# A change to a kernel

A Trainium2 kernel in raw Bass. Each change is traced through the code before it is run; then its result is given, and at the end why.

## The inputs

From the reference program:

~~~python
D_MODEL = 1024
BATCH = 1
SEQ = 1024
DEPTH = 1
HEAD_DIM = 64
BLOCK = 128
WINDOW = 128
A_Q_HEADS = 8
A_KV_HEADS = 2
A_GROUP = A_Q_HEADS // A_KV_HEADS
B_HEADS = 8
N_BRANCHES = 2
ROPE_THETA = 10000.0
RMS_EPS = 1e-6
_ffn_raw = (8 * D_MODEL + 2) // 3
D_FF = ((_ffn_raw + 255) // 256) * 256
A_Q_W = A_Q_HEADS * HEAD_DIM
A_KV_W = A_KV_HEADS * HEAD_DIM
B_W = B_HEADS * HEAD_DIM
GATE_W = N_BRANCHES * D_MODEL
IN_SPLITS = [A_Q_W, A_KV_W, A_KV_W, B_W, B_W, B_W, B_HEADS, GATE_W]
IN_OFFSETS = list(np.cumsum(IN_SPLITS)[:-1])
IN_W = int(sum(IN_SPLITS))
N_ADA = 6
kernel_name = "hybrid_swa_sink_fox_gated_block"
_drawn_inputs = setup_inputs
def setup_inputs(seed: int = 0) -> dict:
    key = jax.random.key(seed)
    ks = jax.random.split(key, 20)
    f32 = jnp.float32
    nrm = lambda k, shape, s: jax.random.normal(k, shape, f32) * s
    x = nrm(ks[0], (BATCH, SEQ, D_MODEL), 1.0)
    c = nrm(ks[1], (BATCH, D_MODEL), 1.0)
    positions = jnp.broadcast_to(jnp.arange(SEQ, dtype=jnp.int32), (BATCH, SEQ))
    w_ada = nrm(ks[2], (DEPTH, D_MODEL, N_ADA * D_MODEL), 0.5 * D_MODEL ** -0.5)
    b_ada = nrm(ks[3], (DEPTH, N_ADA * D_MODEL), 0.01)
    g_pre_mix = 1.0 + nrm(ks[4], (DEPTH, D_MODEL), 0.05)
    g_post_mix = 1.0 + nrm(ks[5], (DEPTH, D_MODEL), 0.05)
    w_in = nrm(ks[6], (DEPTH, D_MODEL, IN_W), D_MODEL ** -0.5)
    b_f = 1.0 + nrm(ks[7], (DEPTH, B_HEADS), 0.1)
    sinks = nrm(ks[8], (DEPTH, A_Q_HEADS), 0.5)
    w_branch_a = nrm(ks[9], (DEPTH, A_Q_W, D_MODEL), A_Q_W ** -0.5)
    w_branch_b = nrm(ks[10], (DEPTH, B_W, D_MODEL), B_W ** -0.5)
    w_out = nrm(ks[11], (DEPTH, D_MODEL, D_MODEL), D_MODEL ** -0.5)
    g_pre_ffn = 1.0 + nrm(ks[12], (DEPTH, D_MODEL), 0.05)
    g_post_ffn = 1.0 + nrm(ks[13], (DEPTH, D_MODEL), 0.05)
    w_ffn_in = nrm(ks[14], (DEPTH, D_MODEL, 2 * D_FF), D_MODEL ** -0.5)
    w_ffn_out = nrm(ks[15], (DEPTH, D_FF, D_MODEL), D_FF ** -0.5)
    return {"x": x, "c": c, "positions": positions, "w_ada": w_ada, "b_ada": b_ada,
            "g_pre_mix": g_pre_mix, "g_post_mix": g_post_mix, "w_in": w_in, "b_f": b_f,
            "sinks": sinks, "w_branch_a": w_branch_a, "w_branch_b": w_branch_b,
            "w_out": w_out, "g_pre_ffn": g_pre_ffn, "g_post_ffn": g_post_ffn,
            "w_ffn_in": w_ffn_in, "w_ffn_out": w_ffn_out}
def setup_inputs(seed=0):
    import zlib
    import numpy as np
    out = dict(_drawn_inputs(seed))
    spreads = {}
    factors = {'b_ada': 3.299, 'b_f': 4.09, 'sinks': 8.0, 'g_post_ffn': 2.702}
    for name, (base, spread) in spreads.items():
        noise = np.random.default_rng([zlib.crc32(name.encode()), seed]).standard_normal(out[name].shape)
        drawn = base * np.exp(spread * noise) if base else spread * noise
        out[name] = __import__('jax').numpy.asarray(drawn.astype(out[name].dtype))
    for name, factor in factors.items():
        out[name] = (out[name] * factor).astype(out[name].dtype)
    return out
~~~

## The kernel

This version passes the check below. Parts that the changes do not touch are left out, as marked.

~~~python
from contextlib import ExitStack
import math
import concourse.bass as bass
from concourse import mybir
F32 = mybir.dt.float32
F32R = mybir.dt.float32r
BF16 = mybir.dt.bfloat16
I32 = mybir.dt.int32
ALU = mybir.AluOpType
ACT = mybir.ActivationFunctionType
P = 128
HALF = 64
NT = 512
EPS = 1e-6
BIG = 3.0e38
MASKED = -1.0e30
ROUND = 1.5 * 2.0 ** 23
TURN = (6.28125, 0.0019350051879882812, 3.019813448190689e-07, 1.0253376273028358e-11)
PI_BELOW = 3.1415925
BR_BANK = (4, 5, 6, 3)
TERMS = ((0, 0), (0, 1), (1, 0))
def hybrid_layer(nc, x, c, positions, w_ada, b_ada, g_pre_mix, g_post_mix, w_in, b_f, sinks,
                 w_branch_a, w_branch_b, w_out, g_pre_ffn, g_post_ffn, w_ffn_in, w_ffn_out,
                 inv_freq, out):
    S, D = x.shape[1], x.shape[2]
    NTOK = S // P
    KD = D // P
    CH = S // NT
    FT = w_ffn_out.shape[1] // P
    DFF = FT * P
    HD = HALF
    A_Q, A_KV, B_H = sinks.shape[1], 2, b_f.shape[1]
    C_QA = 0
    C_KA = C_QA + A_Q * HD
    C_VA = C_KA + A_KV * HD
    C_QB = C_VA + A_KV * HD
    C_KB = C_QB + B_H * HD
    C_VB = C_KB + B_H * HD
    C_F = C_VB + B_H * HD
    C_G = C_F + B_H
    VB_W, VA_W = B_H * HD, A_KV * HD
    WV = VB_W + B_H + VA_W
    SM = 1.0 / math.sqrt(HD)
    assert (S, D, HD, VB_W, A_Q, B_H) == (1024, 1024, 64, 512, 8, 8)
    oT_dram = nc.dram_tensor("oT_dram", (8, P, S), F32, kind="Internal").ap()
    x1_dram = nc.dram_tensor("x1_dram", (NTOK, P, D), F32, kind="Internal").ap()
    ncum_dram = nc.dram_tensor("ncum_dram", (B_H, S), F32, kind="Internal").ap()
    base = (nc.sbuf_base + 63) // 64 * 64
    KB = 1024
    def at(name, off, shape, dt=F32):
        return nc.alloc_sbuf_tensor_at(name, shape, dt, offset=base + off)
    cursor = [0]
    def small(name, shape, dt=F32):
        size = 2 if dt == BF16 else 4
        for n in shape[1:]:
            size *= n
        o = cursor[0]
        cursor[0] += (size + 31) // 32 * 32
        return at(name, o, shape, dt)
# ... lines 60 to 66 left out
    adac = small("adac", [P, 48])
    a_mix = small("a_mix", [P, KD])
    a_ffn = small("a_ffn", [P, KD])
# ... lines 70 to 79 left out
    ssq = small("ssq", [P, 32])
# ... lines 81 to 85 left out
    rms = small("rms", [P, 32])
    rstd = small("rstd", [P, 32])
    P_END = (cursor[0] + 63) // 64 * 64
    H0 = P_END
    W0 = H0 + 64 * KB
    R0 = W0 + 24 * KB
    R_SIZE = nc.sbuf_usable_end - base - R0
    assert R_SIZE >= int(128.5 * KB), R_SIZE
    act_hl = [at(f"act_{s}", H0 + i * 32 * KB, [P, KD, S], F32R) for i, s in enumerate(("hi", "lo"))]
    wraw = at("wraw", W0, [P, 2, KD, P])
    w_hl = [at(f"w_{s}", W0 + (1 + i) * 8 * KB, [P, 2, KD, P], F32R) for i, s in enumerate(("hi", "lo"))]
    CS = 72 * KB + 8 * KD * WV
# ... lines 98 to 126 left out
    adaraw = at("adaraw", R0 + CS - 8 * KB, [P, 2, KD, P])
    ada_acc2 = at("ada_acc2", R0 + CS, [P, 2, P])
    grow = at("grow", R0 + CS, [P, 2, D])
    woraw = at("woraw", R0 + CS + 8 * KB, [P, 2, D])
    xr = at("xr", R0 + 64 * KB, [P, 2, D])
    x1 = at("x1", R0 + 72 * KB, [P, 2, D])
    xn = at("xn", R0 + 80 * KB, [P, 4, D])
    htmp2 = at("htmp2", R0 + 96 * KB, [P, 2, NT])
    junk2 = at("junk2", R0 + 100 * KB, [P, D])
    diag = at("diag", R0 + 96 * KB, [P, 4, P])
    act_ff = at("act_ff", R0, [P, FT, S])
    sl = at("sl", R0 + CS - 8 * KB, [P, 4, NT])
    w2raw = at("w2raw", R0 + 88 * KB, [P, 2, NT])
    w2_hl = [at(f"w2_{s}", R0 + (92 + 4 * i) * KB, [P, 2, NT], F32R) for i, s in enumerate(("hi", "lo"))]
    ah_hl = [at(f"ah_{s}", H0 + 8 * i * KB, [P, 2, S], F32R) for i, s in enumerate(("hi", "lo"))]
    y0 = at("y0", H0 + 16 * KB, [P, NTOK, NT])
    x1r = at("x1r", H0 + 32 * KB, [P, 4, D])
    fin = at("fin", H0 + 48 * KB, [P, 2, D])
    junk3 = at("junk3", H0 + 56 * KB, [P, D])
    PAIRS = 8
    NU = PAIRS * NTOK * 2
    def parts(u):
        return u // 16, (u % 16) // 2, u % 2
    def width(u):
        p, i, _ = parts(u)
        return P * (min(i + 1, 2) if p < 4 else i + 1)
    def first_block(u):
        p, i, _ = parts(u)
        return max(i - 1, 0) if p < 4 else 0
    def scores_slot(u):
        return s_sb[:, u % 3] if u % 3 < 2 else s_sb2[:, :]
    def v_of(u, blk, lo):
        p, _, h = parts(u)
        v = va_hl[:, blk, h] if p < 4 else vb_hl[:, blk, 2 * (p - 4) + h]
        return v[:, 0] if lo else v.rearrange("p a d -> p (a d)")
# ... lines 162 to 176 left out
    chunks = [(0, 0, k_hl, 1, "rope"), (0, 1, k_hl, 1, "rope"), (1, 0, q_hl, 0, "rope"), (1, 1, q_hl, 0, "rope")]
    CUM_STEP = 2
    mm_at = {u: [] for u in range(NU)}
    evac_at = {u: [] for u in range(NU)}
    chunk_bank = [0, 1, 2, 3]
    q_chunk = {0: (2, 3)}
    for p in range(PAIRS - 1):
        if p < 3:
            q_chunk[p + 1] = (len(chunks), len(chunks) + 1)
            for ch in range(CH):
                for s in range(8):
                    mm_at[16 * p + 8 * ch + s].append((len(chunks), 3 * s, 3 * s + 3))
                for part in range(4):
                    evac_at[16 * p + 8 * ch + 8 + part].append((len(chunks), part))
                chunk_bank.append(2 * ((len(chunks) + 1) % 2))
                chunks.append((p + 2, ch, q_hl, (p + 1) % 2, "rope"))
        else:
            q_chunk[p + 1] = (len(chunks) + 2, len(chunks) + 3)
            for j in range(4):
                steps = 4 if p == 3 or j == 0 else 3
                per = 3 * KD // steps
                for s in range(steps):
                    mm_at[16 * p + 4 * j + s].append((len(chunks), per * s, per * s + per))
# ... lines 200 to 202 left out
    N_ROPE = 10
    N_ATT = 13
    N_BR = 3 * KD
    N_FF = N_ATT + N_BR
    N_ADA = 4 * KD
    def h_bank(g):
        return g % 4 if g < 2 * KD else 2 + g % 2
    def y_bank(t):
        return (0, 2, 4, 6, 0, 4, 6, 0)[t]
    with ExitStack() as ctx:
        PS = ctx.enter_context(nc.psum_tensor("PS", [P, 8, NT], F32))
        def sem(name):
            return ctx.enter_context(nc.semaphore(name))
        par_in, bc_in = sem("par_in"), sem("bc_in")
        x_in = [sem("x_in0"), sem("x_in1")]
        ada_in = [sem("ada_in0"), sem("ada_in1")]
        ada2_in = [sem("ada2_in0"), sem("ada2_in1")]
        wv_in = [sem(f"wv_in{k}") for k in range(KD)]
        w_in_s = [sem("w_in_s0"), sem("w_in_s1")]
# ... lines 222 to 226 left out
        xt_ready, h_hi, h_tmp, h_lo = sem("xt_ready"), sem("h_hi"), sem("h_tmp"), sem("h_lo")
        ssq_ok, var_ok, rms_ok, rstd_ok, xn_ok = (sem("ssq_ok"), sem("var_ok"), sem("rms_ok"), sem("rstd_ok"),
                                                  sem("xn_ok"))
# ... lines 230 to 234 left out
        w_hi_ok, w_split = sem("w_hi_ok"), sem("w_split")
# ... lines 236 to 242 left out
        ob_in, ob_hi_ok, ob_split = sem("ob_in"), sem("ob_hi_ok"), sem("ob_split")
        g_ready, g_done = sem("g_ready"), sem("g_done")
        br_ready, br_taken, merged_ok = sem("br_ready"), sem("br_taken"), sem("merged_ok")
        wo_in = [sem("wo_in0"), sem("wo_in1")]
        wo_hi_ok, wo_split, m_hi_ok, m_split = sem("wo_hi_ok"), sem("wo_split"), sem("m_hi_ok"), sem("m_split")
        gcol_ok, diag_ok, grow_ready, grow_ok = sem("gcol_ok"), sem("diag_ok"), sem("grow_ready"), sem("grow_ok")
        xr_in = [sem("xr_in0"), sem("xr_in1")]
        x1_out = [sem("x1_out0"), sem("x1_out1")]
        y_ready, y_sq, y_var, y_rms = sem("y_ready"), sem("y_sq"), sem("y_var"), sem("y_rms")
        y_taken, x1_ok, x1_sq, x1_var, x1_rms, x1_rstd = (sem("y_taken"), sem("x1_ok"), sem("x1_sq"), sem("x1_var"),
                                                          sem("x1_rms"), sem("x1_rstd"))
        ff_ready, silu_ok, ff_ok = sem("ff_ready"), sem("silu_ok"), sem("ff_ok")
        w2_in = [sem("w2_in0"), sem("w2_in1")]
        w2_hi_ok, w2_split = sem("w2_hi_ok"), sem("w2_split")
        ah_hi_ok, ah_split, ah_used = sem("ah_hi_ok"), sem("ah_split"), sem("ah_used")
        z_ready, z_taken, z_sq, z_var, z_rms, fin_ok = (sem("z_ready"), sem("z_taken"), sem("z_sq"), sem("z_var"),
                                                        sem("z_rms"), sem("fin_ok"))
        x1r_in = [sem(f"x1r_in{i}") for i in range(4)]
        done = [sem("done0"), sem("done1")]
        block = ctx.enter_context(nc.Block())
# ... lines 263 to 271 left out
        UNIT = 48
        @block.sync
        def _(sp):
# ... lines 275 to 296 left out
            for n in range(N_ATT):
                if n >= 2:
                    sp.wait_ge(w_split, n - 1)
                if n == 0:
                    sp.dma_start(wraw[:, 0], w_in_v[:, :, C_KA:C_KA + P]).then_inc(w_in_s[0], UNIT)
                elif n < 5:
                    for f, col in enumerate((C_QA + (n - 1) * HD, C_QA + (n + 3) * HD)):
                        sp.dma_start(wraw[:, n % 2, :, f * HD:(f + 1) * HD],
                                     w_in_v[:, :, col:col + HD]).then_inc(w_in_s[n % 2], 16 + 16 * f)
                else:
                    col = (C_KB, C_QB)[(n - 5) % 2] + (n - 5) // 2 * P
                    sp.dma_start(wraw[:, n % 2], w_in_v[:, :, col:col + P]).then_inc(w_in_s[n % 2], UNIT)
                if n > 5 and n % 2 == 0:
                    p = 4 + (n - 5) // 2
                    slot = 1 - p % 2
                    if p == 4:
                        sp.wait_ge(cum_taken, CH)
                        sp.dma_start(ncum_dram, ncum[:, :]).then_inc(cum_out, 16)
                        sp.wait_ge(cum_out, 16)
# ... lines 316 to 322 left out
            with sp.Fori(1, KD // 2 + 1) as it:
                for mm in range(2):
                    col = it * (2 * P) + (mm - 2) * P
                    for j in range(3):
                        n = N_ATT + 3 * mm + j
                        src = w_in_v[:, :, bass.ds(col + (C_G + j * D), P)] if j < 2 else None
                        sp.wait_ge(w_split, it * 6 + (n - 1 - 6))
                        if j < 2:
                            sp.dma_start(wraw[:, n % 2], src)\
                                .then_inc(w_in_s[n % 2], UNIT)
                        else:
                            for f in range(2):
# ... lines 335 to 385 left out
        def _(pool):
            step = [0]
            def link(ins):
                step[0] += 1
                ins.then_inc(pool_step, 1)
                pool.wait_ge(pool_step, step[0])
# ... lines 392 to 411 left out
            def take_wait():
                pool.tensor_tensor(scratch[:, :], ones[:, 0:1], ones[:, 0:1], ALU.mult)
            def split_unit(slot, loads, n, att=False):
                pool.wait_ge(w_in_s[slot], loads)
                if not att:
                    take_wait()
                pool.tensor_copy(w_hl[0][:, slot], wraw[:, slot]).then_inc(w_hi_ok, 1)
                pool.wait_ge(w_hi_ok, n + 1)
                pool.tensor_tensor(w_hl[1][:, slot], wraw[:, slot], w_hl[0][:, slot].bitcast(F32), ALU.subtract)\
                    .then_inc(w_split, 1)
            def split_att(n):
                if n >= 2:
                    pool.wait_ge(proj_ready, 2 * (n - 1))
                split_unit(n % 2, UNIT * (n // 2 + 1), n, att=True)
            def rope_chunk(j):
                n, ch, dst, slot, _ = chunks[j]
                cols = slice(ch * NT, (ch + 1) * NT)
                pool.wait_ge(proj_taken, j + 1)
                pool.tensor_tensor(rope_a[:, :], rope_a[:, :], rope_b[:, :], ALU.add).then_inc(rope_sum, 1)
                pool.wait_ge(rope_sum, j + 1)
                if j >= 4:
                    pool.wait_ge(s_ready, 16 * (n - 2))
                pool.tensor_copy(dst[0][:, slot, cols], rope_a[:, :]).then_inc(rope_hi, 1)
                pool.wait_ge(rope_hi, j + 1)
                pool.tensor_tensor(dst[1][:, slot, cols], rope_a[:, :], dst[0][:, slot, cols].bitcast(F32),
                                   ALU.subtract).then_inc(rope_done, 1)
            split_att(0)
            split_att(1)
# ... lines 440 to 443 left out
            for n in range(7, N_ATT):
                split_att(n)
            pool.wait_ge(proj_ready, len(chunks))
            with pool.Fori(0, KD // 2) as it:
                for mm in range(2):
# ... lines 449 to 451 left out
                            pool.wait_ge(g_ready, it * 8 + (4 * mm + 4))
                        elif r == 1:
                            pool.wait_ge(br_ready, it * 8 + (4 * mm + 4))
                        else:
                            pool.wait_ge(g_ready, it * 8 + (4 * mm + 6))
                        split_unit(n % 2, it * (3 * UNIT) + UNIT * (n // 2 + 1), it * 6 + n)
            for n, last_use in ((N_FF, g_ready), (N_FF + 1, br_ready)):
                pool.wait_ge(last_use, 4 + 4 * KD)
                split_unit(n % 2, UNIT * (n // 2 + 1), n)
            for t in range(NTOK):
                if t >= 4:
                    pool.wait_ge(xt_ready, 3 * KD)
                pool.wait_ge(x1_rstd, t + 1)
                pool.tensor_scalar(xn[:, t % 4], x1[:, t % 2], rstd[:, 16 + t:17 + t], None, ALU.mult).then_inc(xn_ok, 1)
            with pool.Fori(0, FT - 1) as it:
                for j in range(2):
                    n = N_FF + 2 + j
                    pool.wait_ge(ff_ready, it * 4 + (2 * j + 2))
                    split_unit(n % 2, it * UNIT + UNIT * (n // 2 + 1), it * 2 + n)
            for half in range(2):
                with pool.Fori(0, FT // 2) as it:
                    for j in range(2):
                        i0 = FT * half + j
                        pool.wait_ge(w2_in[j], it * 16 + 16 * (FT // 2 * half + 1))
                        pool.wait_ge(ah_used, it * 2 + (i0 + 1))
                        take_wait()
# ... lines 478 to 482 left out
        def _(act):
            def norm_rows(half):
                act.wait_ge(x_in[half], 64)
                for t in range(4 * half, 4 * half + 4):
                    nc.scalar.activation(junk[:, :], xin[:, t], ACT.Square, accum_out=ssq[:, t:t + 1]).then_inc(ssq_ok, 1)
                    act.wait_ge(ssq_ok, t + 1)
                act.wait_ge(var_ok, half + 1)
                nc.scalar.activation(rms[:, 4 * half:4 * half + 4], var[:, 4 * half:4 * half + 4], ACT.Sqrt)\
                    .then_inc(rms_ok, 1)
                act.wait_ge(rstd_ok, half + 1)
                for t in range(4 * half, 4 * half + 4):
                    ins = nc.scalar.activation(xin[:, t], xin[:, t], ACT.Copy, scale=rstd[:, t:t + 1])
                ins.then_inc(xn_ok, 1)
            def h_hi_part(g, scale, shift):
                act.wait_ge(xt_ready, g + 1)
                k, half = g % KD, g // KD % 2
                nc.scalar.activation(act_hl[0][:, k, half * NT:(half + 1) * NT], PS[:, h_bank(g)], ACT.Identity,
                                     bias=shift[:, k:k + 1], scale=scale[:, k:k + 1]).then_inc(h_hi, 1)
            def v_hi_part(t):
                act.wait_ge(v_ready, 2 * t + 1)
                nc.scalar.activation(va_hl[:, t, :, 0, :], PS[:, 7, B_H:B_H + VA_W].rearrange("p (h d) -> p h d", h=A_KV),
                                     ACT.Copy).then_inc(v_hi_ok, 1)
                act.wait_ge(v_ready, 2 * t + 2)
                nc.scalar.activation(vb_hl[:, t, :, 0, :], PS[:, 5 + t % 2, 0:VB_W].rearrange("p (h d) -> p h d", h=B_H),
                                     ACT.Copy).then_inc(v_hi_ok, 1)
# ... lines 508 to 525 left out
            def exps(u):
                w = width(u) + (u < 64)
                act.wait_ge(s_taken, u + 1)
                if u >= 8:
                    act.wait_ge(rden_ok, (u - 8) // 2 + 1)
                probs = scores_slot(u)[:, 0:w]
                nc.scalar.activation(probs, probs, ACT.Exp, bias=nmax[:, u % 8:u % 8 + 1],
                                     scale=-1.0, accum_out=den[:, u % 8:u % 8 + 1]).then_inc(p_ready, 1)
            def group_hi(g, slot, n):
                act.wait_ge(grp_ready, g + 1)
                if slot >= 4:
                    act.wait_ge(pv_done, slot - 3)
                nc.scalar.activation(pt_hl[0][:, slot % 4, 0:n], PS[:, 5 + g % 2, 0:n], ACT.Copy).then_inc(grp_hi, 1)
            def out_tile(tile):
                g = o_group[tile]
                act.wait_ge(grp_ready, g + 1)
                if tile >= 4:
                    act.wait_ge(o_out[tile % 4], 16 * (tile // 4))
                nc.scalar.activation(ostage[:, tile % 4], PS[:, 5 + g % 2, 0:P], ACT.Copy).then_inc(grp_hi, 1)
                return g
            def send_tile(tile):
                act.wait_ge(grp_hi, o_group[tile] + 1)
                p, i = tile // NTOK, tile % NTOK
                act.dma_start(oT_dram[p, :, i * P:(i + 1) * P], ostage[:, tile % 4]).then_inc(o_out[tile % 4], 16)
# ... lines 550 to 573 left out
            def gate(m4, m2, j):
                act.wait_ge(g_ready, m4 + (j + 5))
                act.wait_ge(merged_ok, m2 + (j % 2 + 1))
                nc.scalar.activation(sg[:, j], PS[:, j], ACT.Sigmoid).then_inc(g_done, 1)
            def outputs_hi(p):
                nc.scalar.activation(ob_hl[0][:, p], merged[:, p], ACT.Copy).then_inc(ob_hi_ok, 1)
# ... lines 580 to 586 left out
            def merged_hi(k, half):
                cols = slice(half * NT, (half + 1) * NT)
                nc.scalar.activation(act_hl[0][:, k, cols], merged[:, k, cols], ACT.Copy).then_inc(m_hi_ok, 1)
            act.wait_ge(br_ready, 4 + 4 * KD)
            act.wait_ge(merged_ok, 2 + 2 * KD)
# ... lines 592 to 596 left out
                merged_hi(k, 1)
            for i in range(2):
                for hb in range(2):
                    act.wait_ge(grow_ready, 2 * i + hb + 1)
                    nc.scalar.activation(grow[:, i, hb * NT:(hb + 1) * NT], PS[:, 6 + hb], ACT.Copy).then_inc(grow_ok, 1)
            def y_squares(t):
                b = y_bank(t)
                act.wait_ge(y_ready, t + 1)
                if t > 0:
                    act.wait_ge(x1_sq, t)
                else:
                    act.wait_ge(m_split, 2 * KD)
                nc.scalar.activation(junk2[:, :], PS[:, b:b + 2].rearrange("p a n -> p (a n)"), ACT.Square,
                                     accum_out=ssq[:, 8 + t:9 + t]).then_inc(y_sq, 1)
                act.wait_ge(y_var, t + 1)
                nc.scalar.activation(rms[:, 8 + t:9 + t], var[:, 8 + t:9 + t], ACT.Sqrt).then_inc(y_rms, 1)
            def x1_squares(t):
                act.wait_ge(x1_ok, t + 1)
                nc.scalar.activation(junk2[:, :], x1[:, t % 2], ACT.Square, accum_out=ssq[:, 16 + t:17 + t])\
                    .then_inc(x1_sq, 1)
                act.wait_ge(x1_var, t + 1)
                nc.scalar.activation(rms[:, 16 + t:17 + t], var[:, 16 + t:17 + t], ACT.Sqrt).then_inc(x1_rms, 1)
            for t in range(NTOK):
                y_squares(t)
                x1_squares(t)
                if t in (4, 7):
                    for k in range(KD):
                        h_hi_part(KD * (2 + (t - 4) // 3) + k, a_ffn, adac[:, 3 * KD:4 * KD])
            with act.Fori(0, FT // 2) as it:
                for ff in range(2):
                    for ch in range(CH):
                        act.wait_ge(ff_ready, it * 8 + (4 * ff + ch + 1))
                        act.wait_ge(ff_ok, it * 4 + (2 * ff + ch + 1))
                        nc.scalar.activation(sl[:, 2 * ff + ch], PS[:, 4 * ff + ch], ACT.Silu).then_inc(silu_ok, 1)
            act.wait_ge(ff_ready, 4 * FT)
            act.wait_ge(ff_ok, 4 + 2 * FT)
            for half in range(2):
                with act.Fori(0, FT // 2) as it:
                    for j in range(2):
                        act.wait_ge(ah_used, it * 2 + (FT * half + j + 1))
                        nc.scalar.activation(ah_hl[0][:, j], act_ff[:, bass.ds(it * 2 + j, 1), :]
                                             .rearrange("p a n -> p (a n)"), ACT.Copy).then_inc(ah_hi_ok, 1)
                if half == 0:
# ... lines 640 to 645 left out
            for t in range(NTOK):
                act.wait_ge(z_ready, NTOK + t + 1)
                act.wait_ge(z_sq, NTOK + t)
                nc.scalar.activation(junk3[:, 0:NT], PS[:, t], ACT.Square, accum_out=ssq_b[:, t:t + 1]).then_inc(z_sq, 1)
                act.wait_ge(z_var, t + 1)
                nc.scalar.activation(rms[:, 24 + t:25 + t], var[:, 24 + t:25 + t], ACT.Sqrt).then_inc(z_rms, 1)
        @block.vector
        def _(dve):
            step = [0]
            def link(ins):
                step[0] += 1
                ins.then_inc(dve_step, 1)
                dve.wait_ge(dve_step, step[0])
            nc.vector.memset(credit[:, 0:1], 0.0).then_inc(merged_ok, 2)
            nc.vector.memset(credit[:, 1:2], 0.0).then_inc(ff_ok, 4)
            nc.vector.memset(credit[:, 2:3], 0.0).then_inc(br_taken, 4)
            nc.vector.memset(credit[:, 3:4], 0.0).then_inc(ah_used, 2)
# ... lines 663 to 666 left out
            def norm_rows(half):
                cols = slice(4 * half, 4 * half + 4)
                dve.wait_ge(ssq_ok, 4 * half + 4)
                nc.vector.tensor_scalar(var[:, cols], ssq[:, cols], 1.0 / D, EPS, ALU.mult, ALU.add).then_inc(var_ok, 1)
                dve.wait_ge(rms_ok, half + 1)
                nc.vector.reciprocal(rstd[:, cols], rms[:, cols]).then_inc(rstd_ok, 1)
            dve.wait_ge(bc_in, 64)
            link(nc.vector.tensor_scalar(nsink[:, :], sinkb[:, :], -1.0, None, ALU.mult))
# ... lines 675 to 693 left out
            nc.vector.scalar_tensor_tensor(out=a_mix[:, :], in0=adac[:, KD:2 * KD], scalar=1.0,
                                           in1=pcols[:, 7 * KD:8 * KD], op0=ALU.add, op1=ALU.mult).then_inc(ada_taken, 1)
            dve.wait_ge(ada_taken, 1)
            def h_lo_part(g, scale, shift, tmp):
                k, half = g % KD, g // KD % 2
                dve.wait_ge(h_hi, g + 1)
                nc.vector.tensor_scalar(tmp[:, g % 2], PS[:, h_bank(g)], scale[:, k:k + 1], shift[:, k:k + 1],
                                        ALU.mult, ALU.add).then_inc(h_tmp, 1)
                dve.wait_ge(h_tmp, g + 1)
                cols = slice(half * NT, (half + 1) * NT)
                nc.vector.tensor_tensor(act_hl[1][:, k, cols], tmp[:, g % 2], act_hl[0][:, k, cols].bitcast(F32),
                                        ALU.subtract).then_inc(h_lo, 1)
            def v_lo_part(t):
                dve.wait_ge(v_hi_ok, 2 * t + 1)
                if t == 0:
                    dve.wait_ge(bc_in, 64)
                nc.vector.tensor_tensor(z[:, t], PS[:, 7, 0:B_H], bfb[:, :], ALU.add)
                nc.vector.tensor_tensor(va_hl[:, t, :, 1, :], PS[:, 7, B_H:B_H + VA_W].rearrange("p (h d) -> p h d", h=A_KV),
                                        va_hl[:, t, :, 0, :].bitcast(F32), ALU.subtract).then_inc(v_taken, 1)
                dve.wait_ge(v_hi_ok, 2 * t + 2)
                nc.vector.tensor_tensor(vb_hl[:, t, :, 1, :], PS[:, 5 + t % 2, 0:VB_W].rearrange("p (h d) -> p h d", h=B_H),
                                        vb_hl[:, t, :, 0, :].bitcast(F32), ALU.subtract).then_inc(v_taken, 1)
# ... lines 716 to 776 left out
            def group_lo(g, slot, n):
                dve.wait_ge(grp_hi, g + 1)
                nc.vector.tensor_tensor(pt_hl[1][:, slot % 4, 0:n], PS[:, 5 + g % 2, 0:n],
                                        pt_hl[0][:, slot % 4, 0:n].bitcast(F32), ALU.subtract).then_inc(grp_lo, 1)
# ... lines 781 to 816 left out
            for u in range(NU + 2):
# ... lines 818 to 829 left out
                for j, part in evac_at[u] if u < NU else ():
# ... lines 831 to 834 left out
                    else:
                        dve.wait_ge(proj_hi, j - N_ROPE + 1)
                        nc.vector.tensor_tensor(dst[1][:, slot, cols], PS[:, chunk_bank[j]], dst[0][:, slot, cols].bitcast(F32),
                                                ALU.subtract).then_inc(proj_taken, 1)
            for p in range(8):
                dve.wait_ge(ob_hi_ok, p + 1)
                nc.vector.tensor_tensor(ob_hl[1][:, p], merged[:, p], ob_hl[0][:, p].bitcast(F32), ALU.subtract)\
                    .then_inc(ob_split, 1)
            with dve.Fori(0, KD // 2) as it:
                for mm in range(2):
                    for j in range(4):
# ... lines 846 to 852 left out
                        nc.vector.tensor_reduce(out=ada_acc2[:, a % 2], in_=adaraw[:, a % 2].rearrange("p k n -> p n k"),
                                                op=ALU.add, axis=mybir.AxisListType.X).then_inc(acc_ready, 1)
                    for j in range(4):
                        dve.wait_ge(g_done, it * 8 + (4 * mm + j + 5))
# ... lines 857 to 863 left out
            def merged_lo(k, half):
                cols = slice(half * NT, (half + 1) * NT)
                dve.wait_ge(m_hi_ok, half * KD + k + 1)
                nc.vector.tensor_tensor(act_hl[1][:, k, cols], merged[:, k, cols], act_hl[0][:, k, cols].bitcast(F32),
                                        ALU.subtract).then_inc(m_split, 1)
            dve.wait_ge(merged_ok, 2 + 2 * KD)
            for k in range(KD):
# ... lines 871 to 888 left out
            def residual(t):
                b = y_bank(t)
                dve.wait_ge(y_sq, t + 1)
                nc.vector.tensor_scalar(var[:, 8 + t:9 + t], ssq[:, 8 + t:9 + t], 1.0 / D, EPS, ALU.mult, ALU.add).then_inc(y_var, 1)
                dve.wait_ge(y_rms, t + 1)
                link(nc.vector.reciprocal(rstd[:, 8 + t:9 + t], rms[:, 8 + t:9 + t]))
                if t == 0:
                    dve.wait_ge(grow_ok, 4)
                if t >= 2:
                    dve.wait_ge(x1_out[t % 2], 16 * (t // 2))
                    dve.wait_ge(xn_ok, 2 + t - 1)
                nc.vector.scalar_tensor_tensor(out=x1[:, t % 2], in0=PS[:, b:b + 2].rearrange("p a n -> p (a n)"),
                                               scalar=rstd[:, 8 + t:9 + t], in1=grow[:, 0], op0=ALU.mult,
                                               op1=ALU.mult).then_inc(y_taken, 1)
                dve.wait_ge(y_taken, t + 1)
                dve.wait_ge(xr_in[t % 2], 16 * (t // 2 + 1))
                nc.vector.tensor_tensor(x1[:, t % 2], x1[:, t % 2], xr[:, t % 2], ALU.add).then_inc(x1_ok, 1)
                dve.wait_ge(x1_sq, t + 1)
                nc.vector.tensor_scalar(var[:, 16 + t:17 + t], ssq[:, 16 + t:17 + t], 1.0 / D, EPS, ALU.mult, ALU.add).then_inc(x1_var, 1)
                dve.wait_ge(x1_rms, t + 1)
                nc.vector.reciprocal(rstd[:, 16 + t:17 + t], rms[:, 16 + t:17 + t]).then_inc(x1_rstd, 1)
            for t in range(NTOK):
                residual(t)
                if t in (4, 7):
                    for k in range(KD):
                        h_lo_part(KD * (2 + (t - 4) // 3) + k, a_ffn, adac[:, 3 * KD:4 * KD], htmp2)
            with dve.Fori(0, FT // 2) as it:
                for ff in range(2):
                    for ch in range(CH):
                        dve.wait_ge(silu_ok, it * 4 + (2 * ff + ch + 1))
                        dve.wait_ge(ff_ready, it * 8 + (4 * ff + 2 + ch + 1))
                        nc.vector.tensor_tensor(act_ff[:, bass.ds(it * 2 + ff, 1), ch * NT:(ch + 1) * NT]
                                                .rearrange("p a n -> p (a n)"), PS[:, 4 * ff + 2 + ch], sl[:, 2 * ff + ch],
                                                ALU.mult).then_inc(ff_ok, 1)
            for half in range(2):
                with dve.Fori(0, FT // 2) as it:
                    for j in range(2):
                        dve.wait_ge(ah_hi_ok, it * 2 + (FT * half + j + 1))
                        nc.vector.tensor_tensor(ah_hl[1][:, j], act_ff[:, bass.ds(it * 2 + j, 1), :]
                                                .rearrange("p a n -> p (a n)"), ah_hl[0][:, j].bitcast(F32),
                                                ALU.subtract).then_inc(ah_split, 1)
                if half == 0:
                    for t in range(NTOK):
                        dve.wait_ge(z_ready, t + 1)
                        nc.vector.tensor_copy(y0[:, t], PS[:, t]).then_inc(z_taken, 1)
            for t in range(NTOK):
                dve.wait_ge(z_sq, NTOK + t + 1)
                link(nc.vector.tensor_tensor(ssq[:, 24 + t:25 + t], ssq[:, 24 + t:25 + t], ssq_b[:, t:t + 1], ALU.add))
                nc.vector.tensor_scalar(var[:, 24 + t:25 + t], ssq[:, 24 + t:25 + t], 1.0 / D, EPS, ALU.mult, ALU.add).then_inc(z_var, 1)
                dve.wait_ge(z_rms, t + 1)
                link(nc.vector.reciprocal(rstd[:, 24 + t:25 + t], rms[:, 24 + t:25 + t]))
# ... lines 940 to 946 left out
                link(ins)
                nc.vector.tensor_tensor(fin[:, t % 2], fin[:, t % 2], x1r[:, t % 4], ALU.add).then_inc(fin_ok, 1)
        @block.tensor
        def _(pe):
            def product(out_ap, lhs, rhs, first, last):
                for i, (a, b) in enumerate(TERMS):
                    ins = nc.tensor.matmul(out_ap, lhs[a], rhs[b], start=first and i == 0, stop=last and i == 2)
                return ins
            def transpose_group(g, src):
                k = g % KD
                if 4 <= g < 2 * KD:
                    pe.wait_ge(h_tmp, g - 3)
                elif g >= 2 * KD + 2:
                    pe.wait_ge(h_tmp, g - 1)
                for tt in range(4):
                    ins = nc.tensor.transpose(PS[:, h_bank(g), tt * P:(tt + 1) * P], src[:, tt, k * P:(k + 1) * P], ident[:, :])
                ins.then_inc(xt_ready, 1)
            pe.wait_ge(par_in, 96)
            pe.wait_ge(const_ok, 1)
            nc.tensor.transpose(PS[:, 5, 0:88], prow[:, :], ident[0:88, 0:88]).then_inc(prow_ready, 1)
            pe.wait_ge(xn_ok, 1)
            for g in range(4):
                transpose_group(g, xin[:, 0:4])
# ... lines 970 to 977 left out
            def values(t):
                cols = slice(t * P, (t + 1) * P)
                pe.wait_ge(h_lo, KD * (1 + t // 4))
                if t == 0:
                    pe.wait_ge(wv_split, KD)
# ... lines 983 to 994 left out
            values(0)
            pe.wait_ge(xn_ok, 2)
            for t in range(2):
                for g in range(KD + 4 * t, KD + 4 * t + 4):
                    transpose_group(g, xin[:, 4:8])
                values(t + 1)
            def project(j, first, end):
                n, ch = chunks[j][:2]
                bank = chunk_bank[j]
                if first == 0:
                    pe.wait_ge(w_split, n + 1)
                    if j == 0:
                        pe.wait_ge(h_lo, 2 * KD)
# ... lines 1008 to 1022 left out
            def cumulate(cc):
                if cc == 0:
                    pe.wait_ge(nlf_ok, 1)
                    pe.wait_ge(proj_taken, 1)
                else:
                    pe.wait_ge(cum_taken, cc)
                for tt in range(4):
                    t = 4 * cc + tt
                    dst = PS[0:B_H, 0, tt * P:(tt + 1) * P]
                    nc.tensor.matmul(dst, nlf[:, t], tri[:, :], start=True, stop=False)
                    ins = nc.tensor.matmul(dst, pref[:, t], ones[:, :], start=False, stop=True)
                ins.then_inc(cum_ready, 1)
# ... lines 1035 to 1058 left out
            def free_bank(g):
                if g < 2:
                    pe.wait_ge(v_taken, 2 * NTOK)
                else:
                    kind, n = group_kind[g - 2]
                    pe.wait_ge(*((grp_lo, n + 1) if kind == "p" else (grp_hi, g - 1)))
            def transpose_p(u):
                pe.wait_ge(p_ready, u + 1)
                for g, slot, blocks in p_groups[u]:
                    free_bank(g)
                    for b in blocks:
                        ins = nc.tensor.transpose(PS[:, 5 + g % 2, (b - blocks[0]) * P:(b - blocks[0] + 1) * P],
                                                  scores_slot(u)[:, b * P:(b + 1) * P], ident[:, :])
                    ins.then_inc(grp_ready, 1)
# ... lines 1073 to 1099 left out
            for u in range(NU + 3):
# ... lines 1101 to 1114 left out
                if 1 <= u <= NU:
                    times_v(u - 1)
            pe.wait_ge(proj_taken, len(chunks))
            pe.wait_ge(s_taken, NU)
            pe.wait_ge(o_taken, NU // 2)
            pe.wait_ge(grp_hi, len(group_kind))
            pe.wait_ge(grp_lo, np_groups)
            with pe.Fori(0, KD // 2) as it:
                for mm in range(2):
                    for r in range(3):
                        n = N_ATT + 3 * mm + r
                        pe.wait_ge(w_split, it * 6 + (n + 1))
                        if r < 2:
                            for ch in range(CH):
# ... lines 1129 to 1155 left out
            def out_proj(t, k):
                b = y_bank(t)
                for hb in range(2):
                    ins = product(PS[:, b + hb], [a[:, k, t * P:(t + 1) * P] for a in act_hl],
                                  [w[:, k, hb * NT:(hb + 1) * NT] for w in ob_hl], k == 0, k == KD - 1)
                if k == KD - 1:
                    ins.then_inc(y_ready, 1)
# ... lines 1163 to 1174 left out
                    nc.tensor.matmul(PS[:, 6 + r % 2], ones[:, :], diag[:, :, :].rearrange("p a n -> p (a n)"),
                                     start=True, stop=True).then_inc(grow_ready, 1)
            pe.wait_ge(m_split, 2 * KD)
            for t in range(3, NTOK):
                if t == 3:
                    pe.wait_ge(grow_ok, 4)
                else:
                    pe.wait_ge(y_taken, {4: 1, 5: 3, 6: 4, 7: 5}[t])
                if t == 5:
                    pe.wait_ge(xn_ok, 2 + 4)
                    pe.wait_ge(y_taken, 2)
                for k in range(KD):
                    out_proj(t, k)
                    if t == 5:
                        transpose_group(2 * KD + k, xn)
            pe.wait_ge(xn_ok, 2 + NTOK)
            for k in range(KD):
                transpose_group(3 * KD + k, xn)
            pe.wait_ge(h_lo, 4 * KD)
            pe.wait_ge(y_taken, NTOK)
            with pe.Fori(0, FT // 2) as it:
                for ff in range(2):
                    for j in range(2):
                        n = N_FF + 2 * ff + j
                        pe.wait_ge(w_split, it * 4 + (n + 1))
                        for ch in range(CH):
                            if j == 0 and ch == 0:
                                pe.wait_ge(ff_ok, it * 4 + (2 * ff + 2))
                            for k in range(KD):
                                ins = product(PS[:, 4 * ff + 2 * j + ch], [w[:, n % 2, k] for w in w_hl],
                                              [a[:, k, ch * NT:(ch + 1) * NT] for a in act_hl], k == 0, k == KD - 1)
                            ins.then_inc(ff_ready, 1)
            def down(t, j, first, last):
                return product(PS[:, t], [a[:, j, t * P:(t + 1) * P] for a in ah_hl], [w[:, j] for w in w2_hl], first, last)
            pe.wait_ge(ff_ok, 4 + 2 * FT)
            for half in range(2):
                def operands(it, j):
                    pe.wait_ge(ah_split, it * 2 + (FT * half + j + 1))
                    pe.wait_ge(w2_split, it * 2 + (FT * half + j + 3))
                for j in range(2):
                    operands(0, j)
# ... lines 1216 to 1244 left out
_INS = ["x", "c", "positions", "w_ada", "b_ada", "g_pre_mix", "g_post_mix", "w_in", "b_f", "sinks", "w_branch_a",
        "w_branch_b", "w_out", "g_pre_ffn", "g_post_ffn", "w_ffn_in", "w_ffn_out"]
_OUT = ((1, 1024, 1024), "float32")
def _inverse_frequencies():
    import numpy as np
    half = np.arange(0, 64, 2, dtype=np.float32) / np.float32(64)
    return np.tile(np.float32(1.0) / (np.float32(10000.0) ** half), 4).reshape(128, 1).astype(np.float32)
def kernel(**inputs):
# ... lines 1253 to 1258 left out
    def give(name, a):
        arrays[f"in_{name}_dram"] = a
        args.append(nc.dram_tensor(f"in_{name}_dram", a.shape, mb.dt.from_np(a.dtype), kind="ExternalInput").ap())
# ... lines 1262 to 1264 left out
    args.append(nc.dram_tensor("out_0_dram", _OUT[0], mb.dt.from_np(np.dtype(_OUT[1])), kind="ExternalOutput").ap())
# ... lines 1266 to 1268 left out
~~~

## The check

Each version is built for the chip and then run in the instruction-level simulator with its race detector on. The run must end, and the outputs must be finite and agree with the reference within bounds. A version can fail by a data race, a semaphore race, a deadlock, NaN or inf, wrong values, a read of memory that it has not written, or a refusal by the build. The simulator fills memory that was never written with NaN and refuses most reads of bytes that still belong to an earlier tile.

## Change 1, to the kernel above

~~~diff
--- before.py
+++ after.py
@@ -133,6 +133,7 @@
     xn = at("xn", R0 + 80 * KB, [P, 4, D])
     htmp2 = at("htmp2", R0 + 96 * KB, [P, 2, NT])
     junk2 = at("junk2", R0 + 100 * KB, [P, D])
+    junk_x = at("junk_x", R0 + CS + 8 * KB, [P, D])
     diag = at("diag", R0 + 96 * KB, [P, 4, P])
     act_ff = at("act_ff", R0, [P, FT, S])
     sl = at("sl", R0 + CS - 8 * KB, [P, 4, NT])
@@ -184,10 +185,11 @@
         if p < 3:
             q_chunk[p + 1] = (len(chunks), len(chunks) + 1)
             for ch in range(CH):
-                for s in range(8):
-                    mm_at[16 * p + 8 * ch + s].append((len(chunks), 3 * s, 3 * s + 3))
+                first, steps = 6 * ch, 6 + 4 * ch
+                for s in range(steps):
+                    mm_at[16 * p + first + s].append((len(chunks), 3 * KD * s // steps, 3 * KD * (s + 1) // steps))
                 for part in range(4):
-                    evac_at[16 * p + 8 * ch + 8 + part].append((len(chunks), part))
+                    evac_at[16 * p + first + steps + part].append((len(chunks), part))
                 chunk_bank.append(2 * ((len(chunks) + 1) % 2))
                 chunks.append((p + 2, ch, q_hl, (p + 1) % 2, "rope"))
         else:
@@ -209,6 +211,11 @@
         return g % 4 if g < 2 * KD else 2 + g % 2
     def y_bank(t):
         return (0, 2, 4, 6, 0, 4, 6, 0)[t]
+    MIX_ORDER = [("residual", 0), ("residual", 1), ("norm", 0), ("residual", 2), ("norm", 1), ("norm", 2),
+                 ("residual", 3), ("norm", 3), ("half", 0)]
+    for t in range(4, NTOK):
+        MIX_ORDER += [("residual", t), ("norm", t)]
+    MIX_ORDER.append(("half", 1))
     with ExitStack() as ctx:
         PS = ctx.enter_context(nc.psum_tensor("PS", [P, 8, NT], F32))
         def sem(name):
@@ -249,8 +256,8 @@
         xr_in = [sem("xr_in0"), sem("xr_in1")]
         x1_out = [sem("x1_out0"), sem("x1_out1")]
         y_ready, y_sq, y_var, y_rms = sem("y_ready"), sem("y_sq"), sem("y_var"), sem("y_rms")
-        y_taken, x1_ok, x1_sq, x1_var, x1_rms, x1_rstd = (sem("y_taken"), sem("x1_ok"), sem("x1_sq"), sem("x1_var"),
-                                                          sem("x1_rms"), sem("x1_rstd"))
+        y_taken, x1_ok, x1_sq, x1_var, x1_rms = (sem("y_taken"), sem("x1_ok"), sem("x1_sq"), sem("x1_var"),
+                                                          sem("x1_rms"))
         ff_ready, silu_ok, ff_ok = sem("ff_ready"), sem("silu_ok"), sem("ff_ok")
         w2_in = [sem("w2_in0"), sem("w2_in1")]
         w2_hi_ok, w2_split = sem("w2_hi_ok"), sem("w2_split")
@@ -458,12 +465,17 @@
             for n, last_use in ((N_FF, g_ready), (N_FF + 1, br_ready)):
                 pool.wait_ge(last_use, 4 + 4 * KD)
                 split_unit(n % 2, UNIT * (n // 2 + 1), n)
-            for t in range(NTOK):
-                if t >= 4:
-                    pool.wait_ge(xt_ready, 3 * KD)
-                pool.wait_ge(x1_rstd, t + 1)
-                pool.tensor_scalar(xn[:, t % 4], x1[:, t % 2], rstd[:, 16 + t:17 + t], None, ALU.mult).then_inc(xn_ok, 1)
-            with pool.Fori(0, FT - 1) as it:
+            for g in range(2 * KD, 4 * KD):
+                k, half = g % KD, g // KD % 2
+                cols = slice(half * NT, (half + 1) * NT)
+                pool.wait_ge(h_tmp, g + 1)
+                pool.tensor_tensor(act_hl[1][:, k, cols], htmp2[:, g % 2], act_hl[0][:, k, cols].bitcast(F32), ALU.subtract)\
+                    .then_inc(h_lo, 1)
+            for j in range(2):
+                pool.wait_ge(ff_ready, 3 + j)
+                n = N_FF + 2 + j
+                split_unit(n % 2, UNIT * (n // 2 + 1), n)
+            with pool.Fori(1, FT - 1) as it:
                 for j in range(2):
                     n = N_FF + 2 + j
                     pool.wait_ge(ff_ready, it * 4 + (2 * j + 2))
@@ -603,7 +615,7 @@
                 b = y_bank(t)
                 act.wait_ge(y_ready, t + 1)
                 if t > 0:
-                    act.wait_ge(x1_sq, t)
+                    act.wait_ge(y_sq, t)
                 else:
                     act.wait_ge(m_split, 2 * KD)
                 nc.scalar.activation(junk2[:, :], PS[:, b:b + 2].rearrange("p a n -> p (a n)"), ACT.Square,
@@ -612,22 +624,32 @@
                 nc.scalar.activation(rms[:, 8 + t:9 + t], var[:, 8 + t:9 + t], ACT.Sqrt).then_inc(y_rms, 1)
             def x1_squares(t):
                 act.wait_ge(x1_ok, t + 1)
-                nc.scalar.activation(junk2[:, :], x1[:, t % 2], ACT.Square, accum_out=ssq[:, 16 + t:17 + t])\
+                if t > 0:
+                    act.wait_ge(x1_sq, t)
+                nc.scalar.activation(junk_x[:, :], x1[:, t % 2], ACT.Square, accum_out=ssq[:, 16 + t:17 + t])\
                     .then_inc(x1_sq, 1)
                 act.wait_ge(x1_var, t + 1)
                 nc.scalar.activation(rms[:, 16 + t:17 + t], var[:, 16 + t:17 + t], ACT.Sqrt).then_inc(x1_rms, 1)
-            for t in range(NTOK):
-                y_squares(t)
-                x1_squares(t)
-                if t in (4, 7):
+            for kind, t in MIX_ORDER:
+                if kind == "residual":
+                    y_squares(t)
+                elif kind == "norm":
+                    x1_squares(t)
+                else:
                     for k in range(KD):
-                        h_hi_part(KD * (2 + (t - 4) // 3) + k, a_ffn, adac[:, 3 * KD:4 * KD])
-            with act.Fori(0, FT // 2) as it:
+                        h_hi_part(KD * (2 + t) + k, a_ffn, adac[:, 3 * KD:4 * KD])
+            def silu(ff, ch):
+                nc.scalar.activation(sl[:, 2 * ff + ch], PS[:, 4 * (1 - ff) + ch], ACT.Silu).then_inc(silu_ok, 1)
+            for ff in range(2):
+                for ch in range(CH):
+                    act.wait_ge(ff_ready, (1, 3, 5, 6)[2 * ff + ch])
+                    silu(ff, ch)
+            with act.Fori(1, FT // 2) as it:
                 for ff in range(2):
                     for ch in range(CH):
                         act.wait_ge(ff_ready, it * 8 + (4 * ff + ch + 1))
                         act.wait_ge(ff_ok, it * 4 + (2 * ff + ch + 1))
-                        nc.scalar.activation(sl[:, 2 * ff + ch], PS[:, 4 * ff + ch], ACT.Silu).then_inc(silu_ok, 1)
+                        silu(ff, ch)
             act.wait_ge(ff_ready, 4 * FT)
             act.wait_ge(ff_ok, 4 + 2 * FT)
             for half in range(2):
@@ -903,23 +925,43 @@
                 dve.wait_ge(y_taken, t + 1)
                 dve.wait_ge(xr_in[t % 2], 16 * (t // 2 + 1))
                 nc.vector.tensor_tensor(x1[:, t % 2], x1[:, t % 2], xr[:, t % 2], ALU.add).then_inc(x1_ok, 1)
+            def x1_norm(t):
                 dve.wait_ge(x1_sq, t + 1)
                 nc.vector.tensor_scalar(var[:, 16 + t:17 + t], ssq[:, 16 + t:17 + t], 1.0 / D, EPS, ALU.mult, ALU.add).then_inc(x1_var, 1)
                 dve.wait_ge(x1_rms, t + 1)
-                nc.vector.reciprocal(rstd[:, 16 + t:17 + t], rms[:, 16 + t:17 + t]).then_inc(x1_rstd, 1)
-            for t in range(NTOK):
-                residual(t)
-                if t in (4, 7):
+                link(nc.vector.reciprocal(rstd[:, 16 + t:17 + t], rms[:, 16 + t:17 + t]))
+                if t >= 4:
+                    dve.wait_ge(xt_ready, 3 * KD)
+                nc.vector.tensor_scalar(xn[:, t % 4], x1[:, t % 2], rstd[:, 16 + t:17 + t], None, ALU.mult).then_inc(xn_ok, 1)
+            def h_tmp_part(g):
+                k = g % KD
+                dve.wait_ge(h_hi, g + 1)
+                if g >= 2 * KD + 2:
+                    dve.wait_ge(h_lo, g - 1)
+                nc.vector.tensor_scalar(htmp2[:, g % 2], PS[:, h_bank(g)], a_ffn[:, k:k + 1], adac[:, 3 * KD + k:3 * KD + k + 1],
+                                        ALU.mult, ALU.add).then_inc(h_tmp, 1)
+            for kind, t in MIX_ORDER:
+                if kind == "residual":
+                    residual(t)
+                elif kind == "norm":
+                    x1_norm(t)
+                else:
                     for k in range(KD):
-                        h_lo_part(KD * (2 + (t - 4) // 3) + k, a_ffn, adac[:, 3 * KD:4 * KD], htmp2)
-            with dve.Fori(0, FT // 2) as it:
+                        h_tmp_part(KD * (2 + t) + k)
+            for ff in range(2):
+                for ch in range(CH):
+                    dve.wait_ge(silu_ok, 2 * ff + ch + 1)
+                    dve.wait_ge(ff_ready, (2, 4, 7, 8)[2 * ff + ch])
+                    nc.vector.tensor_tensor(act_ff[:, ff, ch * NT:(ch + 1) * NT], PS[:, 4 * (1 - ff) + 2 + ch],
+                                            sl[:, 2 * ff + ch], ALU.mult).then_inc(ff_ok, 1)
+            with dve.Fori(1, FT // 2) as it:
                 for ff in range(2):
                     for ch in range(CH):
                         dve.wait_ge(silu_ok, it * 4 + (2 * ff + ch + 1))
                         dve.wait_ge(ff_ready, it * 8 + (4 * ff + 2 + ch + 1))
                         nc.vector.tensor_tensor(act_ff[:, bass.ds(it * 2 + ff, 1), ch * NT:(ch + 1) * NT]
-                                                .rearrange("p a n -> p (a n)"), PS[:, 4 * ff + 2 + ch], sl[:, 2 * ff + ch],
-                                                ALU.mult).then_inc(ff_ok, 1)
+                                                .rearrange("p a n -> p (a n)"), PS[:, 4 * (1 - ff) + 2 + ch],
+                                                sl[:, 2 * ff + ch], ALU.mult).then_inc(ff_ok, 1)
             for half in range(2):
                 with dve.Fori(0, FT // 2) as it:
                     for j in range(2):
@@ -1181,18 +1223,44 @@
                 else:
                     pe.wait_ge(y_taken, {4: 1, 5: 3, 6: 4, 7: 5}[t])
                 if t == 5:
-                    pe.wait_ge(xn_ok, 2 + 4)
                     pe.wait_ge(y_taken, 2)
                 for k in range(KD):
                     out_proj(t, k)
-                    if t == 5:
-                        transpose_group(2 * KD + k, xn)
-            pe.wait_ge(xn_ok, 2 + NTOK)
-            for k in range(KD):
+                    for kk in {(4, 6): (0,), (4, 7): (1,)}.get((t, k), (k + 2,) if t == 5 and k + 2 < KD else ()):
+                        if kk == 0:
+                            pe.wait_ge(xn_ok, 2 + 4)
+                            pe.wait_ge(y_taken, 2)
+                        transpose_group(2 * KD + kk, xn)
+            def ff_bank(ff, j, ch):
+                return 4 * (1 - ff) + 2 * j + ch
+            def up(ff, j, ch, n, k):
+                return product(PS[:, ff_bank(ff, j, ch)], [w[:, n % 2, k] for w in w_hl],
+                               [a[:, k, ch * NT:(ch + 1) * NT] for a in act_hl], k == 0, k == KD - 1)
+            pe.wait_ge(h_lo, 3 * KD)
+            pe.wait_ge(y_taken, NTOK - 1)
+            for j in range(2):
+                pe.wait_ge(w_split, N_FF + j + 1)
+                for k in range(KD):
+                    ins = up(0, j, 0, N_FF + j, k)
+                    if j == 1 and k >= 5:
+                        pe.wait_ge(xn_ok, 2 + NTOK)
+                        transpose_group(3 * KD + k - 5, xn)
+                ins.then_inc(ff_ready, 1)
+            for k in range(3, KD):
                 transpose_group(3 * KD + k, xn)
-            pe.wait_ge(h_lo, 4 * KD)
+            for j in range(2):
+                for k in range(KD):
+                    pe.wait_ge(h_lo, 3 * KD + k + 1)
+                    ins = up(0, j, 1, N_FF + j, k)
+                ins.then_inc(ff_ready, 1)
             pe.wait_ge(y_taken, NTOK)
-            with pe.Fori(0, FT // 2) as it:
+            for j in range(2):
+                pe.wait_ge(w_split, N_FF + 2 + j + 1)
+                for ch in range(CH):
+                    for k in range(KD):
+                        ins = up(1, j, ch, N_FF + 2 + j, k)
+                    ins.then_inc(ff_ready, 1)
+            with pe.Fori(1, FT // 2) as it:
                 for ff in range(2):
                     for j in range(2):
                         n = N_FF + 2 * ff + j
@@ -1201,8 +1269,7 @@
                             if j == 0 and ch == 0:
                                 pe.wait_ge(ff_ok, it * 4 + (2 * ff + 2))
                             for k in range(KD):
-                                ins = product(PS[:, 4 * ff + 2 * j + ch], [w[:, n % 2, k] for w in w_hl],
-                                              [a[:, k, ch * NT:(ch + 1) * NT] for a in act_hl], k == 0, k == KD - 1)
+                                ins = up(ff, j, ch, n, k)
                             ins.then_inc(ff_ready, 1)
             def down(t, j, first, last):
                 return product(PS[:, t], [a[:, j, t * P:(t + 1) * P] for a in ah_hl], [w[:, j] for w in w2_hl], first, last)
~~~

### Trace

1. Hunks in order:
   - `junk_x`, 4 KiB at R0+CS+8 KB.
   - Chunk schedule for p<3: 6 and 10 steps instead of 8 and 8.
   - `MIX_ORDER`.
   - Semaphore `x1_rstd` dropped.
   - Pool: the xn multiply goes; h_lo subtractions for g=16..31 come; the first FFN split pair is peeled.
   - ACT: `y_squares` waits `y_sq`, `x1_squares` waits `x1_sq`; the order follows `MIX_ORDER`; silu is peeled and its banks swapped.
   - DVE: `x1_norm` and `h_tmp_part` are new; the gate multiply is peeled.
   - PE: transposes move to t=4/5; the first `up` products are peeled, interleaved and bank-swapped.

2. Space. WV = 512+8+128 = 648 and 8·8·648 = 40.5 KB, so CS = 112.5 KB. `junk_x` covers R0+120.5..124.5 KB, inside the asserted 128.5 KB. It lies on `woraw` (120.5..128.5); `grow` ends at 120.5. Could woraw still be read? The first write is `x1_squares(0)`, after x1_ok 1, hence after y_ready 1. That comes from `out_proj(0, KD-1)`, which follows the reads of every k of `ob_hl`, the split copy of w_out. The wait on wo_split is in left-out lines. On the printed lines the data flow puts all woraw reads first.

3. Chunk schedule.
   - p=0, ch 0 (chunk 4, bank 2): matmuls at u=0..5, ranges 0-4 up to 20-24, evacuation u=6..9.
   - ch 1 (chunk 5, bank 0): u=6..15, bounds 0,2,4,7,9,12,14,16,19,21,24, evacuation 16..19 as before.
   - Chunk 6 (bank 2): u=16..21, evacuation 22..25. Chunk 7 (bank 0) starts at u=22, and chunk 5 left bank 0 at 19.
   - Last, chunk 9: u=38..47, evacuation 48..51, unchanged.

   Does a next chunk now start relatively earlier than its predecessor's evacuation? No: both start in the same u, as with 8/8. Bounds not divisible by 3 already occur with `per` 8. The body of `project` is partly left out, so its inner loop is not judged.

4. Rope on Pool: `pool.wait_ge(s_ready, 16 * (n - 2))` is 16p, and evacuation starts at 16p+6, so the old q slot has been read. Scores for pair p+1 need ch 1 only from i=4, u=16(p+1)+8, after evacuation 16(p+1)+3. No cycle shows.

5. `MIX_ORDER`: r0 r1 n0 r2 n1 n2 r3 n3 half0 r4 n4 .. r7 n7 half1. Could `residual(t)` overwrite `x1[:, t%2]` early, or wait on itself? It waits `xn_ok, 2 + t - 1`: t=2 needs 3 (n0 done), t=3 needs 4 (n1), t=4 needs 5 (n2), t=7 needs 8 (n5). Each norm precedes in DVE order. ACT's read of x1 is covered, as `x1_norm` waits `x1_sq`. ACT runs the same order, so y_var/y_rms and x1_var/x1_rms handshakes meet pairwise. SP's xr loads and x1 stores are left out.

6. Scratch on ACT: `junk2` is now written only by `y_squares`, ordered by y_sq; `junk_x` only by `x1_squares`, ordered by x1_sq. `rstd[:, 16+t]` is written and read on DVE, where the Trainium skill warns that DRAIN does not protect read-after-write; `link(...)` supplies the wait.

7. Half 0 transposes. kk=0 at (4,6), kk=1 at (4,7), kk=2..7 at t=5, k=0..5: eight groups, g=16..23, banks 2/3. Tile 1 held those banks; `y_taken, 2` guards them. Tile 4 accumulates in 0/1 and tile 5 in 4/5, so no zero region is shared. At kk=0 PE waits xn_ok 6, which needs n3 and so y_ready 4, incremented before t=4. g=18 waits h_tmp 17, met by DVE after n3. t=7 needs y_taken 5, r4, after half0, whose transposes ended in t=5. No cycle.

8. act_hl reuse: half 0 writes columns 0..511, read by out_proj t=0..3, all before the transposes in PE order (matmuls complete in order per the Trainium skill's TensorE page). Tiles 4..7 read columns 512 and up. Half 1 writes follow the transposes after t=7.

9. htmp2: DVE writes `htmp2[:, g % 2]` at g≥18 after `h_lo, g - 1`, meaning Pool finished g-2. Pool reads it after `h_tmp, g + 1`, and h_tmp follows h_hi, so `act_hl[0]` is there. g=16 overwrites the old `diag` bytes; r0 waited grow_ok 4. Pool operands are all SBUF: legal.

10. Shared semaphores. h_lo receives 16 increments from DVE, then 16 from Pool. Could they interleave? Pool's first needs h_tmp 17, a later DVE instruction on a strict FIFO engine, and PE's wait for 16 lies before attention. xn_ok receives 2 from ACT, then 8 from DVE; the third follows y_ready from PE, which had already waited for 2. Every wait has one set of increments.

11. `xn[:, t%4]` for t≥4 waits `xt_ready, 3 * KD` = 24, all of half 0. r6 needs xn_ok 7 (n4), which needs xt_ready 24, reached in t=5. Fine.

12. First `up`: banks 4 (j=0, ch 0) and 6 (j=1, ch 0). Tiles 5 and 6 lay in 4..7; `y_taken, NTOK - 1` = 7 frees them. h_lo 24 covers half 0. At j=1, k=5..7, groups 24,25,26 go to banks 2/3 after xn_ok 10, which needs r7 and n7 on inputs already issued. Group 24 waits h_tmp 23, so bank 2's g=22 has been read. `ins` is rebound by `up` only, so the increment sits on the k=7 matmul of up. Groups 27..31 follow. ch 1 waits h_lo 24+k+1 for each k.

13. ff=1 uses banks 0..3. Tile 7 (0/1) is freed by y_taken 8; banks 2/3 by h_lo 32, which implies every h_tmp read.

14. ff_ready counts: 1 bank 4, 2 bank 6, 3 bank 5, 4 bank 7, then 5,6 banks 0,1 and 7,8 banks 2,3. Silu waits (1,3,5,6) for banks 4,5,0,1: match. DVE waits (2,4,7,8) for 6,7,2,3: match. Pool overwrites slot 1 (unit 39 over 37) at 3, the last use of j=0, and slot 0 (unit 40 over 38) at 4, the last use of j=1. Match.

15. Loops from 1. PE it=1, ff=0 waits ff_ok 6 = credit 4 + the two real ones on banks 4..7. ACT it=1 waits 5: sl slot 0 consumed. Pool it=1 waits 6, unit 41: w_in_s 48+48·20 = 48·21, equal to `n//2+1` for 41. Last it=FT-2=20 gives units 79,80 = N_FF+43: 44 units in all, 2·FT. ff_ready totals 88 = 4·FT.

16. Early act_ff writes: slots 0,1 at R0..8 KB after ff_ready 2, past all out_proj reads of whatever weights lie there. `sl` (104.5..112.5) stops where grow begins and clears junk2 (100..104). Its former tenant adaraw was consumed in the branch loop.

17. `x1_rstd` has no printed remaining user. The riskiest new access is the write of banks 4 and 6 during the mix tail; `pe.wait_ge(y_taken, NTOK - 1)` closes it. No fault was found. What remains is the left-out SP waits for xr/x1 and `project` with uneven bounds. The forecast is a pass.

Verdict before the run: it passes the check (chance of passing: 86 in 100).

### Result

The version passed the check.

## Why change 1 passed

A near version deadlocked:

~~~text
DeadlockException: Deadlock detected!
simulate(): machine quiescent with 26 timeline(s) still parked — deadlock:
  core 0 I-2380: parked on SemWait { wait: SyncWait { sync_type: semaphore, id: 204, ant_name: Some("x1_sq"), wait_mode: sem_ge_imm, wait_value: Some(1), wait_reg: None }, receive_overhead_ns: 8 }
  core 0 I-387: parked on SemWait { wait: SyncWait { sync_type: semaphore, id: 203, ant_name: Some("x1_ok"), wait_mode: sem_ge_imm, wait_value: Some(2), wait_reg: None }, receive_overhead_ns: 0 }
[cut]
~~~

From that version to this one:

~~~diff
--- before.py
+++ after.py
@@ -134,4 +134,5 @@
     htmp2 = at("htmp2", R0 + 96 * KB, [P, 2, NT])
     junk2 = at("junk2", R0 + 100 * KB, [P, D])
+    junk_x = at("junk_x", R0 + CS + 8 * KB, [P, D])
     diag = at("diag", R0 + 96 * KB, [P, 4, P])
     act_ff = at("act_ff", R0, [P, FT, S])
@@ -473,5 +474,6 @@
             for j in range(2):
                 pool.wait_ge(ff_ready, 3 + j)
-                split_unit(j, UNIT * ((N_FF + 2 + j) // 2 + 1), N_FF + 2 + j)
+                n = N_FF + 2 + j
+                split_unit(n % 2, UNIT * (n // 2 + 1), n)
             with pool.Fori(1, FT - 1) as it:
                 for j in range(2):
@@ -614,5 +616,5 @@
                 act.wait_ge(y_ready, t + 1)
                 if t > 0:
-                    act.wait_ge(x1_sq, t)
+                    act.wait_ge(y_sq, t)
                 else:
                     act.wait_ge(m_split, 2 * KD)
@@ -623,5 +625,7 @@
             def x1_squares(t):
                 act.wait_ge(x1_ok, t + 1)
-                nc.scalar.activation(junk2[:, :], x1[:, t % 2], ACT.Square, accum_out=ssq[:, 16 + t:17 + t])\
+                if t > 0:
+                    act.wait_ge(x1_sq, t)
+                nc.scalar.activation(junk_x[:, :], x1[:, t % 2], ACT.Square, accum_out=ssq[:, 16 + t:17 + t])\
                     .then_inc(x1_sq, 1)
                 act.wait_ge(x1_var, t + 1)
~~~

The most fragile point is the ACT queue under the new `MIX_ORDER`: `y_squares(1)` now comes before `x1_squares(0)`. The near version kept `act.wait_ge(x1_sq, t)` in `y_squares`. At t=1 that waits for x1_sq 1, which only `x1_squares(0)` raises, later in the same in-order stream. DVE sits in `residual(1)` at `dve.wait_ge(y_sq, t + 1)`, needing 2, so x1_ok stays at 1.

The message fits: one wait on `x1_sq` value 1, I-2380, likely this one, and one on `x1_ok` value 2, I-387, likely in left-out code such as the x1 store. The rule comes from the code: a wait cannot be met by an increment behind it in its own stream.

Here `act.wait_ge(y_sq, t)` points to the preceding `y_squares`. The old wait also ordered the two writers of `junk2`. With it gone, `junk_x` takes the x1 squares, and `act.wait_ge(x1_sq, t)` inside `x1_squares` orders that buffer's own writes. `residual, norm` alternation protected the old wait before the reorder.

On a chip. No chip run of this version is shown, and a pass in the simulator leaves that open.

The trace in hindsight. The forecast was right. Steps 5 and 6 decided it: 5 pairs the ACT and DVE orders (r2 needs xn_ok 3, r3 4, r7 8), and 6 gives each scratch buffer its own semaphore chain. Step 5 did not test the y_sq and x1_sq self-waits against the new order, and step 17 ranked `pe.wait_ge(y_taken, NTOK - 1)` above the place that broke nearby.



Steps 2, 3 and 5 rest partly on left-out lines: woraw's release, the inner loop of `project`, SP's xr and x1 traffic. Step 16's account of adaraw rests partly on unseen waits. For the simulator, the pass settles those doubts.

To carry over. When a change reorders stages on one engine, recheck every wait in those stages for an increment that now lies behind it in the same stream. When such a wait also guarded a shared scratch buffer, check what orders its writers afterwards.
